# A change to a kernel

A Trainium2 kernel in Tile. Each change is traced through the code before it is run; then its result is given, and at the end why.

## The inputs

From the reference program:

~~~python
D_MODEL = 1024
BATCH = 1
SEQ = 256
DEPTH = 2
N_MIXERS = 2
EPS = 1e-6
A_HEADS = 16
A_GROUPS = 4
A_HEAD_DIM = 64
A_WIDTH = A_HEADS * A_HEAD_DIM
CMP_LEN = 32
CMP_STRIDE = 16
CMP_HIDDEN = 256
SLC_LEN = 64
SLC_TOP = 16
WIN = 512
Q_BLOCK = 64
A_KV_COLS = 6 * A_GROUPS * A_HEAD_DIM
A_SPLITS = (A_WIDTH, A_WIDTH + A_KV_COLS, A_WIDTH + A_KV_COLS + 3 * A_HEADS)
A_IN_COLS = 2 * A_WIDTH + A_KV_COLS + 3 * A_HEADS
B_HEADS = 8
B_QK_DIM = 128
B_V_DIM = 256
B_WIDTH = B_HEADS * B_V_DIM
B_QK_COLS = 2 * B_HEADS * B_QK_DIM
CONV_WIDTH = 4
CHUNK = 64
B_SPLITS = (B_QK_COLS, B_QK_COLS + B_WIDTH, B_QK_COLS + B_WIDTH + B_HEADS,
            B_QK_COLS + B_WIDTH + 2 * B_HEADS, B_QK_COLS + 2 * B_WIDTH + 2 * B_HEADS)
B_IN_COLS = B_QK_COLS + 3 * B_WIDTH + 2 * B_HEADS
kernel_name = 'nsa_mlstm_hybrid_block'
_drawn_inputs = setup_inputs
def setup_inputs(seed: int = 0) -> dict:
    key = jax.random.key(seed)
    ks = jax.random.split(key, 20)
    D = D_MODEL
    n_a = (DEPTH + 1) // 2
    n_b = DEPTH // 2
    def nrm(k, shape, s):
        return jax.random.normal(k, shape, jnp.float32) * s
    x = nrm(ks[0], (BATCH, SEQ, D), 1.0)
    c = nrm(ks[1], (BATCH, D), 1.0)
    ada_w = nrm(ks[2], (DEPTH, D, 3 * D), 0.3 * D ** -0.5)
    ada_b = nrm(ks[3], (DEPTH, 3 * D), 0.01)
    norm_g = 1.0 + nrm(ks[4], (DEPTH, D), 0.02)
    final_g = 1.0 + nrm(ks[5], (D,), 0.02)
    a_w_in = nrm(ks[6], (n_a, D, A_IN_COLS), D ** -0.5)
    a_cmp_pe = nrm(ks[7], (n_a, 2, CMP_LEN, A_HEAD_DIM), 0.1)
    a_cmp_w1 = nrm(ks[8], (n_a, 2, CMP_LEN * A_HEAD_DIM, CMP_HIDDEN), (CMP_LEN * A_HEAD_DIM) ** -0.5)
    a_cmp_b1 = nrm(ks[9], (n_a, 2, CMP_HIDDEN), 0.01)
    a_cmp_w2 = nrm(ks[10], (n_a, 2, CMP_HIDDEN, A_HEAD_DIM), CMP_HIDDEN ** -0.5)
    a_cmp_b2 = nrm(ks[11], (n_a, 2, A_HEAD_DIM), 0.01)
    a_w_out = nrm(ks[12], (n_a, A_WIDTH, D), A_WIDTH ** -0.5)
    b_w_in = nrm(ks[13], (n_b, D, B_IN_COLS), D ** -0.5)
    b_conv_w = nrm(ks[14], (n_b, CONV_WIDTH, B_QK_COLS), CONV_WIDTH ** -0.5)
    b_conv_b = nrm(ks[15], (n_b, B_QK_COLS), 0.01)
    b_i_bias = nrm(ks[16], (n_b, B_HEADS), 0.1)
    b_f_bias = jnp.linspace(3.0, 6.0, B_HEADS, dtype=jnp.float32)[None, :] + nrm(ks[17], (n_b, B_HEADS), 0.1)
    b_gate_b = jnp.stack([b_i_bias, b_f_bias], axis=1)
    b_head_g = 1.0 + nrm(ks[18], (n_b, B_WIDTH), 0.02)
    b_w_out = nrm(ks[19], (n_b, B_WIDTH, D), B_WIDTH ** -0.5)
    return {'x': x, 'c': c, 'ada_w': ada_w, 'ada_b': ada_b, 'norm_g': norm_g, 'final_g': final_g,
            'a_w_in': a_w_in, 'a_cmp_pe': a_cmp_pe, 'a_cmp_w1': a_cmp_w1, 'a_cmp_b1': a_cmp_b1,
            'a_cmp_w2': a_cmp_w2, 'a_cmp_b2': a_cmp_b2, 'a_w_out': a_w_out,
            'b_w_in': b_w_in, 'b_conv_w': b_conv_w, 'b_conv_b': b_conv_b, 'b_gate_b': b_gate_b,
            'b_head_g': b_head_g, 'b_w_out': b_w_out}
def setup_inputs(seed=0):
    import zlib
    import numpy as np
    out = dict(_drawn_inputs(seed))
    spreads = {}
    factors = {'ada_b': 8.0,
     'norm_g': 8.0,
     'final_g': 7.202,
     'a_cmp_pe': 7.765,
     'a_cmp_b1': 21.575,
     'a_cmp_b2': 42.338,
     'b_conv_b': 200.0,
     'b_head_g': 136.634}
    for name, (base, spread) in spreads.items():
        noise = np.random.default_rng([zlib.crc32(name.encode()), seed]).standard_normal(out[name].shape)
        drawn = base * np.exp(spread * noise) if base else spread * noise
        out[name] = jnp.asarray(drawn.astype(out[name].dtype))
    for name, factor in factors.items():
        out[name] = (out[name] * factor).astype(out[name].dtype)
    return out
~~~

## The kernel

This version passes the check below. Parts that the changes do not touch are left out, as marked.

~~~python
import numpy as np
import concourse.bacc as bacc
import concourse.bass as bass
import concourse.tile as tile
from concourse import mybir
from concourse.bass_utils import run_bass_kernel_spmd
F32 = mybir.dt.float32
F32R = mybir.dt.float32r
BF16 = mybir.dt.bfloat16
I32 = mybir.dt.int32
AF = mybir.ActivationFunctionType
OP = mybir.AluOpType
AX = mybir.AxisListType
P = 128
SEQ = 256
D = 1024
KC = D // P
SLOPES = [float(np.float32(2.0 ** (-8.0 * h / 16))) for h in range(1, 17)]
BIG = 1e32
class Kernel:
# ... lines 21 to 26 left out
    def bank(self, i):
        return self.pp.tile([P, 512], F32, name=self.nm("bank"), tag=f"b{i}", bufs=1)
    def T(self, pool, shape, dt=F32, tag=None, bufs=1):
        tag = tag or self.nm("one")
        return pool.tile(shape, dt, name=self.nm(tag), tag=tag, bufs=bufs)
    RAW = 10
# ... lines 33 to 35 left out
        self.queue, self.loaded, self.pos, self.rpos = [], 0, 0, 0
        self.homes, self.guests, self.guests_in = {}, {}, False
        self.raws, self.parts, self.used, self.live = {}, {}, set(), []
        self.explicit, self.spare = False, {}
        self.mpos, self.pending = 0, []
    def add(self, kind, shape, *pieces):
        self.queue.append((kind, shape, pieces))
# ... lines 43 to 55 left out
        kind, shape, pieces = self.queue[self.loaded]
# ... lines 57 to 63 left out
            raw = self.pw.tile([P, 1024], F32, name=self.nm("raw"), tag="raw", bufs=self.RAW)
# ... lines 65 to 73 left out
        self.raws[self.loaded] = v
        self.loaded += 1
    def take_raw(self, count):
        self._load()
        out = []
        for _ in range(count):
            while self.queue[self.rpos][0] is not None:
                self.rpos += 1
            n = self.rpos
            self.rpos += 1
            while n >= self.loaded:
                self._load_one()
            out.append(self.raws.pop(n))
            self.used.add(n)
        return out
# ... lines 89 to 126 left out
        raw = self.raws.pop(m)
        hi, lo = self.part_tiles(m)
# ... lines 129 to 143 left out
        self.parts[m] = hi, lo
# ... lines 145 to 154 left out
    def split_next(self):
        self.hi_next()
        self.lo_next()
# ... lines 158 to 164 left out
        for _ in range(3):
# ... lines 166 to 169 left out
    def rms_rsqrt(self, ss, n, bias=None):
        nc, pc = self.nc, self.pc
        bias = self.eps if bias is None else bias
        S = lambda tag: self.T(pc, [P, 2], tag=tag, bufs=2)[:, :n]
        s, v, y, a = S("rq_s"), S("rq_v"), S("rq_y"), S("rq_a")
        nc.scalar.activation(s, ss, AF.Sqrt, scale=1.0 / D, bias=bias)
# ... lines 176 to 181 left out
    def ada_rows(self, bank, raws, n=512, blocks=None):
        nc = self.nc
        w = int(raws[0].shape[2])
        per = int(raws[0].shape[1])
        for b in blocks or range(n // w):
            for k in range(2):
                for j in range(4):
                    kc = 2 * j + k
                    nc.tensor.matmul(
                        bank[32 * j : 32 * j + 32, b * w : b * w + w], self.crep[:, kc], raws[(b * KC + kc) // per][:, kc % per],
                        start=(k == 0), stop=(k == 1), tile_position=(0, 32 * j),
                    )
# ... lines 194 to 196 left out
            tc.tile_pool(name="pc", bufs=1) as self.pc,
            tc.tile_pool(name="pw", bufs=1) as self.pw,
            tc.tile_pool(name="pp", bufs=1, space=bass.MemoryType.PSUM) as self.pp,
        ):
            with tc.tile_pool(name="p1", bufs=1) as self.p1:
                self.setup()
                self.layer1()
            with tc.tile_pool(name="p2", bufs=1) as self.p2:
                self.layer2()
    def warm(self, n, i=7):
        b = self.bank(i)
        for _ in range(n):
            self.nc.tensor.matmul(b, self.still[:, 0:P], self.still, start=True, stop=True)
# ... lines 210 to 220 stand in the diff
        for a in range(2):
# ... lines 222 to 224 left out
        nc.vector.memset(still, 0.0)
# ... lines 226 to 240 stand in the diff
        self.w2v = self.T(self.p1, [P, 2, 64])
# ... lines 242 to 255 left out
        for a in range(2):
            g.iota(self.dc[:, a].rearrange("p i g s -> p (i g) s"), pattern=[[0, 16], [-16, 16]], base=P * a - 31, channel_multiplier=1, allow_small_or_imprecise_dtypes=True)
            for i in range(4):
# ... lines 259 to 265 stand in the diff
        self.identb = self.T(pc, [P, P], BF16)
        self.selh = self.T(pc, [P, 8], F32R)
        g.tensor_copy(self.mask, m32)
# ... lines 269 to 274 left out
        self.prc, self.pra, self.prb = prc, pra, prb
    def small_loads(self):
# ... lines 277 to 286 left out
        self.small.append((self.prb[80:96], row(t["b_head_g"][0])))
        for j in range(2):
            self.small.append((self.b1bc[64 * j : 64 * j + 64], t["a_cmp_b1"][0, j].partition_broadcast(64)))
        self.small.append((self.b2v, t["a_cmp_b2"][0, 1].partition_broadcast(P)))
# ... lines 291 to 296 stand in the diff
        self.stream_init()
        win = t["a_w_in"][0]
        def rows_stream(kk):
            for kind in "qs" if kk < KC - 1 else "sq":
                c0, c1 = (0, 1024) if kind == "q" else (1024, 1792)
# ... lines 302 to 313 stand in the diff
            self.add("s", [P, kn, n], (lambda v: v, winr[:, k0 : k0 + kn, c0 : c0 + n]))
# ... lines 315 to 333 left out
    def first_phase(self, place):
        nc, pc, p1, ident = self.nc, self.pc, self.p1, self.ident
# ... lines 336 to 339 left out
        pca = self.pca = self.T(pc, [P, 96])
        nc.vector.tensor_copy(pca[:, 0:32], bt[:, 0:32])
        self.crep = self.T(pc, [P, KC, 32])
# ... lines 343 to 370 stand in the diff
        def transposed(kc, n, b):
# ... lines 372 to 394 left out
        bank, raws = self.bank(7), self.take_raw(2)
# ... lines 396 to 399 left out
        self.ada_rows(bank, raws, SEQ, (1,))
        A = self.T(pc, [P, 512], tag="adaA", bufs=2)
# ... lines 402 to 408 stand in the diff
        self.guests_in = True
        for n in range(2):
            nc.scalar.activation(*copies[n], AF.Copy)
        rest(0, h32)
        nc.vector.tensor_copy(*copies[3])
# ... lines 414 to 430 stand in the diff
                elif not n:
                    self.mpos = max(place[kk]) + 1
                    self.split_next()
                elif n == 17:
                    self.evac_cmp(acc[4:6])
    def evac_cmp(self, accs):
        nc, p1 = self.nc, self.p1
        self.E, self.F = [], {}
        for n, acc in enumerate(accs):
            E = self.T(p1, [P, 4, 17, 8], tag="tz", bufs=2)
            self.E.append(E)
            nc.vector.memset(E[:, :, 16], 0.0)
            src = acc.rearrange("p (c x r) -> p c r x", c=2, r=2)
            for half in range(2):
# ... lines 445 to 455 stand in the diff
        src = [acc[64 * half : 64 * half + 64].rearrange("p (c k) -> p c k", c=2) for half in range(2)]
        sl = lambda t, h, half: t[64 * h : 64 * h + 64, half::2, br * SEQ : br * SEQ + SEQ]
        for half in range(2):
            nc.scalar.activation(sl(KH, half, half), src[half], AF.Copy)
# ... lines 460 to 464 left out
    def gemm_tok(self, out, wh, wl, kk, a, first, last):
# ... lines 466 to 469 left out
        nc.tensor.matmul(out, self.hl[:, kk, sl], wh, start=False, stop=last, skip_group_check=True)
    def nsa(self, acc):
        nc, t, p1, pc, ident = self.nc, self.t, self.p1, self.pc, self.ident
        KH = self.KH = self.T(p1, [P, 4, 512], F32R, tag="KH")
# ... lines 474 to 480 stand in the diff
            q = self.T(p1, [P, 4, SEQ], F32R, tag="Q", bufs=4)
            parts = []
            for half in range(2):
                src = acc[i][64 * half : 64 * half + 64].rearrange("p (c k) -> p c k", c=2)
                hi = q[64 * half : 64 * half + 64, half::2]
                lo = q[64 - 64 * half : 128 - 64 * half, half::2]
                parts.append((lo, src, hi))
            sc = -0.125 / SLOPES[i]
# ... lines 489 to 527 left out
        self.dup_split((KH, KL), 1, b7)
        self.split_next()
        bg = [self.bank(4), self.bank(6)]
# ... lines 531 to 538 stand in the diff
        hidden(2)
        vg_block(2)
        self.split_next()
        self.S(0)
# ... lines 543 to 560 left out
        nc.scalar.activation(h2, h2, AF.Tanh, scale=0.7978845608028654)
        self.hi_next()
        vs_block(b7, 1)
        nc.scalar.activation(V[0].rearrange("p a k -> p (a k)"), b7, AF.Copy)
        nc.vector.scalar_tensor_tensor(h1, h2, 1.0, h1, op0=OP.add, op1=OP.mult)
        self.lo_next()
        self.scaled(0, 1)
# ... lines 568 to 573 stand in the diff
            nc.tensor.transpose(b[:, k * P : k * P + P], h1[:, k * P : k * P + P], ident)
# ... lines 575 to 579 left out
        for k in range(2):
# ... lines 581 to 600 stand in the diff
            sl = slice(32 * g, 32 * g + 32)
            nc.vector.scalar_tensor_tensor(Vc[sl, g], kb[sl, 64:128], 0.5, self.b2v[sl], op0=OP.mult, op1=OP.add)
# ... lines 603 to 624 stand in the diff
            b = self.bank(3)
            for i in range(4):
                nc.tensor.transpose(b[:, i * P : i * P + P], St[i // 2][:, i % 2, a * P : a * P + P], ident)
# ... lines 628 to 634 stand in the diff
        self.split_next()
        self.softmax(2, (1,))
        z = self.z_steps(1)
# ... lines 638 to 642 left out
        nc.vector.tensor_tensor(Tf, Tf, mn.unsqueeze(2).to_broadcast([P, 32, 16]), op=OP.subtract)
        self.go(z, 8)
# ... lines 645 to 662 stand in the diff
            for i in (0, 1):
                for a in range(2):
                    nc.tensor.transpose(b[:, i * SEQ + a * P : i * SEQ + a * P + P], Pc[a][:, 4 * (2 * i2 + i) : 4 * (2 * i2 + i) + 4].rearrange("p g s -> p (g s)"), ident)
            nc.scalar.activation(PcT[:, 2 * i2 : 2 * i2 + 2].rearrange("p i k -> p (i k)"), b, AF.Copy)
        cmp_transposed(0)
        self.softmax(3, (0,))
        self.scaled(2, 1)
# ... lines 670 to 757 stand in the diff
            yh, yl = rows(k)
            sl = slice(a * P, a * P + P)
            for m, (l, w) in enumerate(((yh, wh), (yh, wl), (yl, wh))):
# ... lines 761 to 772 left out
        self.go(k, 4)
        nc.scalar.activation(self.T(pc, [P, 1]), self.eps, AF.Sqrt)
# ... lines 775 to 780 stand in the diff
            next(steps, None)
    def z_steps(self, n):
        nc, p1 = self.nc, self.p1
        if n == 0:
            self.zs = self.T(p1, [P, 4, 2, SEQ], tag="xT")
        b = self.zbank = self.bank(4)
        for k in range(2):
            hi, lo = self.take()
            for i in range(2):
                for k4 in range(4):
                    sl = slice(k4 * 256 + i * P, k4 * 256 + i * P + P)
                    last = k == 1 and k4 == 3
                    self.gemm_ws(b[:, i * 256 : i * 256 + 256], hi[:, sl], lo[:, sl], 4 * k + k4, first=(k == 0 and k4 == 0 and i == 0), last=last)
                    yield
    def z_tanh(self, n):
        self.zb[n] = self.T(self.p1, [P, 2, SEQ], tag="zb")
        self.nc.scalar.activation(self.zb[n], self.zbank.rearrange("p (i k) -> p i k", i=2), AF.Tanh, scale=0.5)
# ... lines 798 to 817 stand in the diff
        raws = self.take_raw(4)
        bank = self.bank(bi)
        self.ada_rows(bank, raws)
        yield
# ... lines 822 to 828 stand in the diff
        i, gp = n // 2, n % 2
        Q, KH, KL = self.Q[i], self.KH, self.KL
        bx, by = self.bank(0), [self.bank(1 + j) for j in range(2)]
# ... lines 832 to 853 left out
    def softmax(self, n, chunks=range(2)):
        _, mn, sm = self.st[n]
        for a in chunks:
            for j in range(2):
                for br in range(2):
                    v = self.probs(n, j, br, a)
                    self.nc.scalar.activation(v, v, AF.Exp, bias=mn[:, a, br, j : j + 1], scale=-1.0, accum_out=sm[:, a, br, j : j + 1])
    def factors(self, n):
        nc, p1 = self.nc, self.p1
        i, gp = n // 2, n % 2
        sm = self.st[n][2]
        f = self.T(p1, [P, 2, 2, 2], tag="f", bufs=3)
        nc.vector.tensor_scalar(f, sm, 1e-30, None, op0=OP.max)
        nc.vector.reciprocal(f, f)
        nc.vector.tensor_tensor(f, f, self.G.rearrange("p a (b g i) -> p a b g i", b=3, g=4)[:, :, 1:3, 2 * gp : 2 * gp + 2, i], op=OP.mult)
        self.f[n] = f
    def scaled(self, n, j):
# ... lines 871 to 877 stand in the diff
            self.scaled(n, j)
    def T_pair(self, n, j, branches=range(2)):
        nc, p1 = self.nc, self.p1
        for br in branches if not isinstance(branches, int) else (branches,):
            b = self.bank(5 + br)
            for k in range(3):
                nc.tensor.transpose(b[:, k * P : k * P + P], self.st[n][0][j][:, br, k * P : k * P + P], self.ident)
            pt = self.PT[n, j, br] = self.T(p1, [P, 384], tag="PT", bufs=4)
            nc.scalar.activation(pt, b[:, 0:384], AF.Copy)
    def PV(self, n):
        nc = self.nc
        i, gp = n // 2, n % 2
        if gp == 0:
# ... lines 891 to 897 stand in the diff
                    g = 2 * gp + j
                    oo = o[64 * j : 64 * j + 64, P * k : SEQ]
                    rhs = self.PT[n, j, br][:, 0:256] if k == 0 else self.PT[n, j, br][:, 256:384]
# ... lines 901 to 904 left out
    def gated(self, i, step=None):
        nc = self.nc
        if step != 1:
            self.y = self.T(self.p1, [P, 2, SEQ], tag="y32", bufs=2)
            nc.vector.tensor_tensor(self.y, self.ob.rearrange("p (c k) -> p c k", c=2), self.zs[:, i], op=OP.mult)
        if step != 0:
            q = self.Q[i]
            nc.scalar.activation(q[:, 0:2], self.y, AF.Copy)
            nc.vector.tensor_sub(q[:, 2:4], self.y, q[:, 0:2].bitcast(F32))
    def stream_rest(self):
# ... lines 915 to 918 left out
            self.gate_stream(0, n)
# ... lines 920 to 933 stand in the diff
        self.first = len(self.queue)
# ... lines 935 to 955 left out
        self.wo_stream(wo, 8, 16)
# ... lines 957 to 968 stand in the diff
            self.add(None, [P, 2, 512], (lambda v: v, src))
    def gate_sums(self, n, bias, ones, out, bi):
        nc = self.nc
        acc, src = self.T(self.pc, [P, 512], tag="adaA", bufs=2), bias[:, 512 * n : 512 * n + 512]
        raws = self.take_raw(4)
        for kc in range(KC):
            nc.vector.scalar_tensor_tensor(acc, raws[kc // 2][:, kc % 2], self.crep[:, kc, 0:1], src, op0=OP.mult, op1=OP.add)
            src = acc
        parts = [self.T(self.p2, [P, 512], F32R, tag="conv", bufs=2) for _ in range(2)]
        nc.scalar.activation(parts[0], acc, AF.Copy)
        nc.vector.tensor_sub(parts[1], acc, parts[0].bitcast(F32))
        bank = self.bank(bi)
# ... lines 981 to 999 stand in the diff
            yh, yl = rows(k)
            sl = slice(a * P, a * P + P)
            for m, (l, w) in enumerate(((yh, wh), (yh, wl), (yl, wh))):
# ... lines 1003 to 1005 left out
        self.held = getattr(self, "held", [])
# ... lines 1007 to 1028 left out
    def residual(self, pool, gate, a, c0, c1, out, g=None):
# ... lines 1030 to 1033 left out
        (g or nc.vector).tensor_tensor(self.x[:, a, c0:c1], self.x[:, a, c0:c1], tmp, op=OP.add)
    def boundary(self):
        self.turn()
# ... lines 1037 to 1042 stand in the diff
        def hi(n):
            if self.first + n not in self.parts:
                half_made[n] = self.make_hi(self.first + n)
        def lo(n):
# ... lines 1047 to 1051 left out
        held = {}
# ... lines 1053 to 1060 left out
        def scale(a):
# ... lines 1062 to 1064 left out
        h32 = {}
# ... lines 1066 to 1071 left out
        def modulate(a):
            for k4 in range(2):
                b, h = h32[a, k4]
                for k in range(4):
                    kc = 4 * k4 + k
                    c = self.cols1[kc // 2]
                    sh, sc = c[:, kc % 2 : kc % 2 + 1], c[:, 2 + kc % 2 : 3 + kc % 2]
                    if k4:
                        nc.vector.tensor_scalar(h[:, k], b[:, k * P : k * P + P], sc, sh, op0=OP.mult, op1=OP.add)
                    else:
                        nc.scalar.activation(h[:, k], b[:, k * P : k * P + P], AF.Identity, bias=sh, scale=sc)
        def rounded(a):
            for k4 in range(2):
                hh = self.hh[:, 4 * k4 : 4 * k4 + 4, a * P : a * P + P]
# ... lines 1086 to 1092 left out
        def products(out, blocks, a, n, ms=range(3)):
            per = 1024 // n
# ... lines 1095 to 1100 left out
        held[2] = self.take()
        for n in range(4):
            self.T_pair(7, n // 2, n % 2)
            if n < 2:
                self.split_next()
            last(n % 2, n // 2, [2])
        for k in range(3, 8):
# ... lines 1108 to 1113 stand in the diff
        for a in range(2):
# ... lines 1115 to 1118 left out
        for half in range(2):
# ... lines 1120 to 1135 stand in the diff
        modulate(0)
# ... lines 1137 to 1142 left out
        first = [(3 * n, self.take(hold=n > 0)) for n in range(3)]
# ... lines 1144 to 1160 left out
        w.append((4, self.take(hold=True)))
# ... lines 1162 to 1174 left out
        per = 1024 // n
        held = []
# ... lines 1177 to 1197 left out
    def layer2(self):
# ... lines 1199 to 1208 stand in the diff
        def values(a, hs, src):
            nc.scalar.activation(V[:, a, hs, 0:256], src, AF.Copy)
            for j, h in enumerate(range(8)[hs]) if isinstance(hs, slice) else ((None, hs),):
# ... lines 1212 to 1230 left out
        rows = self.T(p2, [8, 9, SEQ], tag="QK")
        gi, xf, e, u, sp, d, ones, Fc, M = [rows[:, n] for n in range(9)]
# ... lines 1233 to 1274 left out
        last = nc.scalar.activation(M, M, AF.Exp, scale=-1.0)
        b = self.bank(2)
        for a in range(2):
# ... lines 1278 to 1284 stand in the diff
            acc = self.T(p2, [P, 2, SEQ], tag="conv", bufs=2)
# ... lines 1286 to 1386 left out
        rows = lambda k: (yh[:, k], yl[:, k])
        def wide_bs():
            return [self.bank(4 + a) for a in range(2)]
        def project(parts):
            for a, c0, c1, out in self.out_proj(pieces, 16, parts, rows, True):
# ... lines 1392 to 1399 left out
                ss = self.T(p2, [P, 2], tag="ss", bufs=5)
# ... lines 1401 to 1419 left out
                else:
                    for os in (slice(0, 512), slice(512, D)):
# ... lines 1422 to 1434 stand in the diff
                y = ys.pop(0)
# ... lines 1436 to 1457 left out
    def gemm_ws(self, out, wh, wl, kk, first, last, skip=True):
# ... lines 1459 to 1462 left out
    def ada_cols(self, raws, g0, b0, s0, s, bi, tag, w):
        nc, pca = self.nc, self.pca
        n = 2 * w * P
        bank = self.bank(bi)
        self.ada_rows(bank, raws, n)
        A = self.T(self.pc, [P, 512], tag="adaA", bufs=2)
        nc.vector.tensor_copy(A[:, :n], bank[:, :n])
        return self.ada_sums(A, g0, b0, s0, s, bi, tag, w)
    def ada_sums(self, A, g0, b0, s0, s, bi, tag, w, full=False):
        nc, pca = self.nc, self.pca
        n = 2 * w * P
# ... lines 1474 to 1485 stand in the diff
    for name, a in arrays.items():
        t[name] = nc.dram_tensor("in_" + name, a.shape, F32, kind="ExternalInput").ap()
    t["out"] = nc.dram_tensor("out", (1, SEQ, D), F32, kind="ExternalOutput").ap()
# ... lines 1489 to 1496 left out
~~~

## The check

Each version is built for the chip and then run in the instruction-level simulator with its race detector on. The run must end, and the outputs must be finite and agree with the reference within bounds. A version can fail by a data race, a semaphore race, a deadlock, NaN or inf, wrong values, a read of memory that it has not written, or a refusal by the build. The simulator fills memory that was never written with NaN and refuses most reads of bytes that still belong to an earlier tile. Tile gives a tile its slot at its first write; tiles of one tag take their slots in the order in which the code first writes them, while other ready work may be reordered; a deadlock over slots is found when the kernel is built.

## Change 1, to the kernel above

~~~diff
--- before.py
+++ after.py
@@ -210,11 +210,12 @@
     def setup(self):
         nc, t, pc = self.nc, self.t, self.pc
         self.x = self.T(pc, [P, 2, D])
-        self.hh = self.T(pc, [P, KC, SEQ], F32R)
-        self.hl = self.T(pc, [P, KC, SEQ], F32R)
+        self.hbuf = self.T(pc, [P, 2 * KC * SEQ + 80], F32R)
+        self.h_views(0)
         xr = t["x"][0].rearrange("(a p) d -> p a d", p=P)
         row = lambda ap: ap.rearrange("(a p) -> a p", p=P)
-        prc = self.T(self.p1, [32, P])
+        first = self.T(self.p1, [P, 512], tag="first")
+        prc = first[0:32, 0:P]
         nc.sync.dma_start(prc[0:8], row(t["c"][0]))
         nc.scalar.dma_start(prc[8:16], row(t["norm_g"][0]))
         nc.scalar.dma_start(prc[16:32], row(t["ada_b"][0, 0:2048]))
@@ -226,15 +227,12 @@
         self.warm(9)
         self.eps = self.T(pc, [P, 1])
         g.memset(self.eps, 1e-6)
-        pra = self.T(self.p1, [57, P])
-        prb = self.T(self.p1, [96, P])
+        pra, prb = first[0:57, P : 2 * P], first[0:96, 2 * P : 3 * P]
         self.ident = self.T(pc, [P, P])
         g.memset(self.ident, 0.0)
         g.affine_select(self.ident, self.ident, pattern=[[-1, P]], compare_op=OP.not_equal, fill=1.0, base=0, channel_multiplier=1)
-        self.sel = self.T(pc, [P, P])
-        g.memset(self.sel, 0.0)
-        for j in range(4):
-            g.memset(self.sel[32 * j : 32 * j + 1], 1.0)
+        self.ones = self.T(pc, [P, P], F32R)
+        g.memset(self.ones.bitcast(F32), 1.0)
         self.b1bc = self.T(self.p1, [P, 256])
         self.b2v = self.T(self.p1, [P, 64])
         self.w2k = self.T(self.p1, [P, 2, 2, 64])
@@ -259,7 +257,7 @@
                 for gg in range(4):
                     g.tensor_scalar(self.dc[:, a, i, gg], self.dc[:, a, i, gg], SLOPES[gg * 4 + i], None, op0=OP.mult)
             g.affine_select(self.dc[:, a].rearrange("p i g s -> p (i g) s"), self.dc[:, a].rearrange("p i g s -> p (i g) s"), pattern=[[0, 16], [-16, 16]], compare_op=OP.is_ge, fill=BIG, base=P * a - 31, channel_multiplier=1)
-        m32 = self.T(self.p1, [P, P])
+        m32 = first[:, 3 * P :]
         g.memset(m32, 0.0)
         g.affine_select(m32, m32, pattern=[[1, P]], compare_op=OP.is_ge, fill=-1e30, base=0, channel_multiplier=-1)
         self.mask = self.T(pc, [P, P], BF16)
@@ -291,6 +289,9 @@
         for j in range(2):
             self.small.append((self.w2k[:, :, j], t["a_cmp_w2"][0, 0].rearrange("(a p) d -> p a d", p=P)))
         self.small.append((self.w2v, t["a_cmp_w2"][0, 1].rearrange("(a p) d -> p a d", p=P)))
+    def h_views(self, c0):
+        n = KC * SEQ
+        self.hh, self.hl = (self.hbuf[:, c0 + n * m : c0 + n * m + n].rearrange("p (k t) -> p k t", k=KC) for m in range(2))
     def layer1(self):
         nc, t, pc, p1 = self.nc, self.t, self.pc, self.p1
         ident = self.ident
@@ -302,12 +303,15 @@
                 self.add(kind, [P, c1 - c0], (lambda v: v, win[kk * P : kk * P + P, c0:c1]))
             return [len(self.queue) - 2, len(self.queue) - 1]
         place = []
+        homes = {1: ("Q", "Q"), 3: ("KH", "KL"), 5: ("Q", "Q"), 7: ("KH",)}
         for kk in range(KC):
-            self.cols_stream(0, kk, P)
-            if kk:
-                tag, bufs = {3: ("KH", 1), 4: ("KL", 1), 7: ("KH", 1)}.get(kk, ("Q", 4))
+            if kk == 0:
+                self.cols_stream(0, 0, P)
+            for m, tag in enumerate(homes.get(kk, ())):
+                if not m:
+                    self.cols_stream(0, P * kk, P * len(homes[kk]))
                 for n in range(2):
-                    self.homes[len(self.queue) - 2 + n] = tag, n if bufs == 1 else 0, bufs
+                    self.homes[len(self.queue) - 2 * len(homes[kk]) + 2 * m + n] = (tag, 0, 4) if tag == "Q" else (tag, n, 1)
             place.append(rows_stream(kk))
         winr = win.rearrange("(k p) m -> p k m", p=P)
         def cols_block(k0, kn, c0, n):
@@ -343,28 +347,32 @@
         nc.vector.tensor_copy(self.crep, pca[:, 0:8].unsqueeze(2).to_broadcast([P, 8, 32]))
         nc.vector.tensor_scalar(pca[:, 24:32], pca[:, 24:32], 1.0, None, op0=OP.add)
         xT = self.T(p1, [P, KC, SEQ], tag="xT")
-        ss = self.T(p1, [P, 2], tag="ss2")
+        ss = self.T(p1, [P, 56], tag="ss2")[:, 0:2]
         nc.scalar.activation(ss[:, 0:1], self.eps, AF.Sqrt)
         xn = [self.T(p1, [P, D], tag=tag) for tag in ("KH", "KL")]
+        self.T(p1, [P, 64])
         for a in range(2):
             nc.scalar.activation(xn[a], self.x[:, a], AF.Square, accum_out=ss[:, a : a + 1])
         r = self.rms_rsqrt(ss, 2)
         for cs in (slice(0, P), slice(P, D)):
             nc.vector.tensor_scalar(xn[1][:, cs], self.x[:, 1, cs], r[:, 1:2], None, op0=OP.mult)
             nc.scalar.activation(xn[0][:, cs], self.x[:, 0, cs], AF.Copy, scale=r[:, 0:1])
-        def rows(kk):
+        def rows(w):
             bank = self.bank(7)
-            self.ada_rows(bank, self.take_raw(2), SEQ)
+            self.ada_rows(bank, self.take_raw(2 * w), SEQ * w)
             A = self.T(pc, [P, 512], tag="adaA", bufs=2)
-            nc.vector.tensor_copy(A[:, :SEQ], bank[:, :SEQ])
+            nc.vector.tensor_copy(A[:, : SEQ * w], bank[:, : SEQ * w])
             return A
-        def modulate(kk, A, lo=None):
-            cols = self.ada_sums(A, 8, 16, 24, kk, 7, "cols", 1)
-            nc.scalar.activation(self.hh[:, kk], xT[:, kk], AF.Identity, bias=cols[:, 0:1], scale=cols[:, 1:2])
+        def columns(kk, A, w=1):
+            cols = self.ada_sums(A, 8, 16, 24, kk, 7, "cols", w)
+            return [(cols[:, n : n + 1], cols[:, w + n : w + n + 1]) for n in range(w)]
+        def modulate(kk, cols, lo=None):
+            sh, sc = cols
+            nc.scalar.activation(self.hh[:, kk], xT[:, kk], AF.Identity, bias=sh, scale=sc)
             h32 = self.T(p1, [P, SEQ], tag="y32", bufs=2)
             if lo:
                 self.make_lo(*lo)
-            nc.vector.tensor_scalar(h32, xT[:, kk], cols[:, 1:2], cols[:, 0:1], op0=OP.mult, op1=OP.add)
+            nc.vector.tensor_scalar(h32, xT[:, kk], sc, sh, op0=OP.mult, op1=OP.add)
             return h32
         def rest(kk, h32):
             nc.vector.tensor_sub(self.hl[:, kk], h32, self.hh[:, kk].bitcast(F32))
@@ -402,7 +410,7 @@
         nc.vector.tensor_copy(A[:, :SEQ], bank[:, :SEQ])
         copies = [transposed(1, 2, self.bank(4))]
         parts = self.make_hi(place[0][0])
-        h32 = modulate(0, A, parts)
+        h32 = modulate(0, columns(0, A)[0], parts)
         copies.append(transposed(3, 2, self.bank(5)))
         copies.append(transposed(6, 2, self.bank(7)))
         copies.append(transposed(5, 1, b6[:, SEQ:]))
@@ -414,17 +422,21 @@
         self.make(place[0][1])
         nc.scalar.activation(*copies[2], AF.Copy)
         acc = self.acc = [self.bank(i) for i in range(7)]
+        cols = []
         for kk in range(KC):
             for n, _ in enumerate(proj(kk)):
                 if (kk, n) == (6, 34):
                     parameters()
                 if kk < KC - 1:
-                    if n == (9 if kk else 17):
-                        A = rows(kk + 1)
+                    w = 2 if kk < KC - 2 else 1
+                    if n == (9 if kk else 24) and kk % 2 == 0:
+                        A = rows(w)
                     elif n == (10 if kk else 18):
                         parts = self.make_hi(place[kk + 1][0])
-                    elif n == 22:
-                        h32 = modulate(kk + 1, A)
+                    elif n == (22 if kk else 31):
+                        if kk % 2 == 0:
+                            cols = columns(kk + 1, A, w)
+                        h32 = modulate(kk + 1, cols.pop(0))
                         self.make_lo(*parts)
                         rest(kk + 1, h32)
                         self.make(place[kk + 1][1])
@@ -445,11 +457,13 @@
                 for par in range(2):
                     dst = E[64 * par : 64 * par + 64, half::2, 0:16].rearrange("p c s u -> p c (s u)")
                     nc.scalar.activation(dst, src[64 * half : 64 * half + 64, :, par], AF.Copy)
-            self.embed(n, 0)
-    def embed(self, n, o):
+            self.embed(n, 0, nc.vector)
+        for n in range(2):
+            self.embed(n, 1, nc.gpsimd)
+    def embed(self, n, o, eng):
         F = self.F[n, o] = self.T(self.p1, [P, 8, 4, 16], tag="PT", bufs=4)
         pe = self.pca[:, 32 + 16 * n + 8 * o : 40 + 16 * n + 8 * o]
-        self.nc.vector.tensor_tensor(F.rearrange("p u g s -> p g s u"), self.E[n][:, :, o : 16 + o], pe.unsqueeze(1).unsqueeze(1).to_broadcast([P, 4, 16, 8]), op=OP.add)
+        eng.tensor_tensor(F.rearrange("p u g s -> p g s u"), self.E[n][:, :, o : 16 + o], pe.unsqueeze(1).unsqueeze(1).to_broadcast([P, 4, 16, 8]), op=OP.add)
     def dup_split(self, K, br, acc):
         nc = self.nc
         KH, KL = K
@@ -474,7 +488,7 @@
         KL = self.KL = self.T(p1, [P, 4, 512], F32R, tag="KL")
         V = self.V = [self.T(p1, [P, 2, SEQ]) for _ in range(2)]
         G = self.G = self.T(p1, [P, 2, 48])
-        self.gate0, self.cols1 = self.T(pc, [P, D], tag="gate"), []
+        self.gate0, self.cols1 = self.T(pc, [P, D], tag="gate"), {}
         Q = self.Q = []
         self.st, self.PT, self.f, self.zb = {}, {}, {}, {}
         def queries(i):
@@ -531,8 +545,6 @@
         vg_block(0)
         queries(2)
         hidden(1)
-        for n in range(2):
-            self.embed(n, 1)
         vg_block(1)
         self.split_next()
         queries(3)
@@ -568,6 +580,11 @@
         self.S(1)
         self.T_pair(0, 0)
         self.split_next()
+        Pc = [self.T(pc, [P, 16, 32], tag="adaA", bufs=2) for _ in range(2)]
+        for a in range(2):
+            nc.gpsimd.memset(Pc[a], 0.0)
+        g0 = self.gate_steps(0, 3)
+        self.go(g0, 1)
         z = self.z_steps(0)
         b = self.bank(3)
         for k in range(2):
@@ -581,20 +598,16 @@
             nc.vector.tensor_copy(hv[:, k, :, 0:16], bv[:, k, 1].rearrange("p (g s) -> p g s", g=4))
         self.T_pair(0, 1)
         self.go(z, 12)
+        self.go(g0, 1)
         self.softmax(1)
-        kb = self.bank(3)
+        kb = self.bank(7)
         for k in range(2):
             nc.tensor.matmul(kb[:, 0:64], self.w2k[:, k].rearrange("p a d -> p (a d)"), hk[:, k], start=(k == 0), stop=(k == 1))
         for k in range(2):
             nc.tensor.matmul(kb[:, 64:128], hv[:, k].rearrange("p g s -> p (g s)"), self.w2v[:, k], start=(k == 0), stop=(k == 1), skip_group_check=True)
-        kc = self.T(p1, [P, 4, 16])
-        nc.vector.tensor_scalar(kc.rearrange("p g s -> p (g s)"), kb[:, 0:64], 0.5, self.pca[:, 88:89], op0=OP.mult, op1=OP.add)
-        KcH = self.T(p1, [P, 4, 160], F32R, tag="tz", bufs=2)
-        KcL = self.T(p1, [P, 4, 160], F32R, tag="tz", bufs=2)
-        nc.gpsimd.memset(KcH.bitcast(F32), 0.0)
-        nc.gpsimd.memset(KcL.bitcast(F32), 0.0)
-        nc.vector.tensor_copy(KcH[:, :, 0:16], kc)
-        nc.vector.tensor_sub(KcL[:, :, 0:16], kc, KcH[:, :, 0:16].bitcast(F32))
+        kc = self.T(p1, [P, 4, 32])
+        nc.gpsimd.memset(kc, 0.0)
+        nc.vector.tensor_scalar(kc[:, :, 0:16], kb[:, 0:64].rearrange("p (g s) -> p g s", g=4), 0.5, self.pca[:, 88:89], op0=OP.mult, op1=OP.add)
         Vc = self.Vc = self.T(p1, [P, 4, 64])
         nc.gpsimd.memset(Vc, 0.0)
         for g in range(4):
@@ -603,22 +616,19 @@
         self.go(z, 4)
         self.z_tanh(0)
         self.z_out(0)
+        self.go(g0, 1)
         St = [self.T(p1, [P, 2, SEQ], tag="y32", bufs=2) for _ in range(2)]
-        KcHf = KcH.rearrange("p g x -> p (g x)")
-        KcLf = KcL.rearrange("p g x -> p (g x)")
         def cmp_scores(i2):
             b = self.bank(3)
             for i in (2 * i2, 2 * i2 + 1):
                 for g in range(4):
-                    for n, kf in enumerate((KcHf, KcLf)):
-                        nc.tensor.matmul(b[:, (i % 2) * SEQ : (i % 2) * SEQ + SEQ], kf[:, g * P : g * P + P], Q[i][:, g], start=(g == 0 and n == 0), stop=(g == 3 and n == 1))
+                    nc.tensor.matmul(b[32 * g : 32 * g + 32, (i % 2) * SEQ : (i % 2) * SEQ + SEQ], kc[:, g], Q[i][:, g].bitcast(F32), start=True, stop=True, tile_position=(0, 32 * g))
             nc.scalar.activation(St[i2].rearrange("p i k -> p (i k)"), b, AF.Copy)
         cmp_scores(0)
-        self.S(2)
         self.factors(1)
         self.scaled(1, 0)
+        self.S(2)
         cmp_scores(1)
-        self.scaled(1, 1)
         self.softmax(2, (0,))
         Tc = self.T(p1, [P, 2, 16, 16], tag="tz", bufs=2)
         def cmp_tokens(a):
@@ -628,7 +638,9 @@
             nc.vector.tensor_tensor(Tc[:, a].rearrange("p (i g) s -> p i g s", i=4), b.rearrange("p (i g s) -> p i g s", i=4, g=4)[:, :, :, 0:16],
                                     self.slc.unsqueeze(2).unsqueeze(3).to_broadcast([P, 4, 4, 16]), op=OP.mult)
         self.PV(0)
+        self.go(g0, 1)
         cmp_tokens(0)
+        self.scaled(1, 1)
         self.T_pair(1, 0)
         nc.scalar.dma_start(self.gate0, t["ada_b"][0:1, 2048:3072].partition_broadcast(P))
         cmp_tokens(1)
@@ -645,18 +657,17 @@
         self.T_pair(1, 1)
         nc.scalar.activation(Tf, Tf, AF.Exp, scale=-1.0)
         self.factors(2)
+        self.scaled(2, 0)
         nc.vector.tensor_reduce(mn, Tf, axis=AX.X, op=OP.add)
         nc.vector.tensor_scalar(mn, mn, 1e-30, None, op0=OP.max)
         nc.vector.reciprocal(mn, mn)
         nc.vector.tensor_tensor(mn.rearrange("p (a i g) -> p a i g", a=2, i=4), mn.rearrange("p (a i g) -> p a i g", a=2, i=4),
                                 G[:, :, 0:16].rearrange("p a (g i) -> p a i g", g=4), op=OP.mult)
-        Pc = [self.T(pc, [P, 16, 32], tag="adaA", bufs=2) for _ in range(2)]
         for a in range(2):
-            nc.gpsimd.memset(Pc[a], 0.0)
             nc.vector.tensor_tensor(Pc[a][:, :, 0:16], Tc[:, a], mn[:, 16 * a : 16 * a + 16].unsqueeze(2).to_broadcast([P, 16, 16]), op=OP.mult)
         self.go(z, 8)
         self.S(3)
-        self.scaled(2, 0)
+        self.go(g0, 1)
         PcT = self.PcT = self.T(p1, [P, 4, SEQ])
         def cmp_transposed(i2):
             b = self.bank(3)
@@ -670,88 +681,92 @@
         self.z_tanh(1)
         self.z_out(1)
         self.PV(1)
+        g1 = self.gate_steps(1, 3)
         self.gated(0, 0)
         self.T_pair(2, 0)
+        self.split_next()
         cmp_transposed(1)
-        g0 = self.gate_steps(0, 4)
-        self.go(g0, 1)
+        z = self.z_steps(2)
+        self.go(z, 4)
         self.T_pair(2, 1)
-        self.go(g0, 1)
         self.softmax(3, (1,))
+        self.factors(3)
         self.S(4)
         self.go(g0, 1)
-        self.factors(3)
         self.scaled(3, 0)
         self.softmax(4)
+        self.go(g1, 1)
+        self.go(z, 4)
         self.PV(2)
         self.scaled(3, 1)
         self.go(g0, 1)
-        g1 = self.gate_steps(1, 3)
-        self.go(g1, 2)
+        self.split_next()
+        self.go(g1, 1)
         self.T_pair(3, 0)
-        self.go(g1, 2)
-        self.split_next()
+        self.go(z, 4)
         self.T_pair(3, 1)
-        self.split_next()
         self.factors(4)
+        self.S(5)
         self.scaled(4, 0)
-        self.S(5)
         self.gated(0, 1)
         self.scaled(4, 1)
         self.softmax(5)
+        self.go(z, 4)
+        self.z_tanh(2)
+        self.go(g1, 1)
         self.PV(3)
         self.gated(1, 0)
-        z = self.z_steps(2)
-        self.go(z, 16)
+        self.z_out(2)
         self.split_next()
-        self.split_next()
-        self.z_tanh(2)
+        self.go(g1, 1)
         self.T_pair(4, 0)
-        self.z_out(2)
-        c0 = self.cols_steps(0, 3)
-        self.go(c0, 1)
+        z = self.z_steps(3)
+        self.go(z, 4)
+        self.T_pair(4, 1)
         self.factors(5)
+        self.S(6)
+        self.go(g1, 1)
         self.scaled(5, 0)
         self.scaled(5, 1)
-        self.T_pair(4, 1)
+        self.softmax(6)
+        c0 = self.cols_sums(0, 3)
         self.go(c0, 1)
-        self.S(6)
-        self.softmax(6)
+        self.go(z, 4)
+        self.PV(4)
+        self.go(g1, 1)
+        self.gated(1, 1)
+        self.go(g1, 1)
+        self.split_next()
         self.go(c0, 1)
-        self.PV(4)
-        self.gated(1, 1)
-        z = self.z_steps(3)
-        self.go(z, 8)
         self.T_pair(5, 0)
-        c1 = self.cols_steps(1, 3)
-        self.go(c1, 1)
+        self.go(z, 4)
+        self.T_pair(5, 1)
         self.factors(6)
+        self.S(7)
         self.scaled(6, 0)
         self.scaled(6, 1)
-        self.T_pair(5, 1)
-        self.go(c1, 1)
-        self.S(7)
         self.softmax(7)
-        self.go(c1, 1)
+        self.go(c0, 2)
+        self.go(z, 4)
+        self.z_tanh(3)
         self.PV(5)
-        self.split_next()
-        self.split_next()
-        self.go(z, 8)
-        self.z_tanh(3)
         self.T_pair(6, 0)
         self.z_out(3)
         self.gated(2)
-        c2 = self.cols_steps(2, 3)
-        self.go(c2, 1)
+        self.split_next()
+        self.go(c0, 1)
+        c1, c2 = self.cols_steps(1, 3), self.cols_sums(2, 6)
+        self.go(c1, 1)
         self.factors(7)
         self.scaled(7, 0)
         self.T_pair(6, 1)
+        self.scaled(7, 1)
+        self.go(c1, 1)
+        self.split_next()
         self.go(c2, 1)
-        self.split_next()
-        self.scaled(7, 1)
         self.PV(6)
+        self.go(c1, 1)
         self.go(c2, 1)
-        self.split_next()
         self.pieces = [[(512 * half, 512 * half + 512, self.bank(2 * a + half)) for half in range(2)] for a in range(2)]
         rows = lambda k: (Q[k // 2][:, k % 2], Q[k // 2][:, 2 + k % 2])
         def out_mm(k, wh, wl, a, c0, c1, out):
@@ -775,6 +790,7 @@
         self.split_next()
         k = part(1)
         self.go(k, 4)
+        self.go(c2, 3)
         self.split_next()
     def go(self, steps, n):
         for _ in range(n):
@@ -798,20 +814,46 @@
     def z_out(self, n):
         ih, gp = n // 2, n % 2
         self.nc.vector.scalar_tensor_tensor(self.zs[:, 2 * ih : 2 * ih + 2, gp], self.zb.pop(n), 1.0, self.zbank.rearrange("p (i k) -> p i k", i=2), op0=OP.add, op1=OP.mult)
+    def sums(self, acc):
+        g, kb = self.nc.vector, 0
+        for _ in range(4):
+            raw = self.take_raw(1)[0]
+            per, w = int(raw.shape[1]), int(raw.shape[2])
+            for k in range(per):
+                b, kc = divmod(kb, KC)
+                kb += 1
+                out, c = acc[:, w * b : w * b + w], self.crep[:, kc, 0:1]
+                if kc:
+                    g.scalar_tensor_tensor(out, raw[:, k], c, out, op0=OP.mult, op1=OP.add)
+                else:
+                    g.tensor_scalar(out, raw[:, k], c, None, op0=OP.mult)
+            yield
     def gate_steps(self, n, bi):
-        nc = self.nc
-        raws = self.take_raw(4)
-        bank = self.bank(bi)
-        self.ada_rows(bank, raws)
-        yield
-        A = self.T(self.pc, [P, 512], tag="adaA", bufs=2)
-        nc.scalar.activation(A, bank, AF.Copy)
+        nc, p1 = self.nc, self.p1
+        acc = self.T(p1, [P, 512], tag="acc" if n else "first")
+        yield from self.sums(acc)
+        parts = [self.T(p1, [P, 512], F32R, tag="tz", bufs=2) for _ in range(2)]
+        nc.scalar.activation(parts[0], acc, AF.Copy)
+        nc.vector.tensor_sub(parts[1], acc, parts[0].bitcast(F32))
         yield
         bank = self.bank(bi)
-        nc.tensor.matmul(bank, self.sel, A, start=True, stop=True)
+        for m, w in enumerate(parts):
+            nc.tensor.matmul(bank, self.ones, w, start=(m == 0), stop=(m == 1))
         yield
         g = self.gate0[:, 512 * n : 512 * n + 512]
         nc.vector.tensor_tensor(g, g, bank, op=OP.add)
+        yield
+    def cols_sums(self, s, bi):
+        nc, pca = self.nc, self.pca
+        acc = self.T(self.p1, [P, 512], tag="acc" if s % 2 else "first")
+        yield from self.sums(acc)
+        bank = self.bank(bi)
+        for k in range(4):
+            nc.tensor.matmul(bank[:, k : k + 1], acc[:, k * P : k * P + P], self.ones[:, 0:1].bitcast(F32), start=True, stop=True)
+        cols = self.cols1[s] = self.T(self.pc, [P, 4], tag="cols1", bufs=4)
+        nc.vector.tensor_tensor(cols[:, 0:2], bank[:, 0:2], pca[:, 72 + 2 * s : 74 + 2 * s], op=OP.add)
+        nc.vector.tensor_tensor(cols[:, 2:4], bank[:, 2:4], pca[:, 80 + 2 * s : 82 + 2 * s], op=OP.add)
+        nc.vector.tensor_tensor(cols[:, 2:4], cols[:, 2:4], pca[:, 64 + 2 * s : 66 + 2 * s], op=OP.mult)
         yield
     def cols_steps(self, s, bi):
         nc = self.nc
@@ -822,7 +864,7 @@
         A = self.T(self.pc, [P, 512], tag="adaA", bufs=2)
         nc.scalar.activation(A, bank, AF.Copy)
         yield
-        self.cols1.append(self.ada_sums(A, 64, 72, 80, s, bi, "cols1", 2))
+        self.cols1[s] = self.ada_sums(A, 64, 72, 80, 2 * s, bi, "cols1", 2)
         yield
     def S(self, n):
         nc, p1 = self.nc, self.p1
@@ -871,7 +913,8 @@
         for br in range(2):
             for a in range(2):
                 v = self.probs(n, j, br, a)
-                self.nc.vector.tensor_scalar(v, v, self.f[n][:, a, br, j : j + 1], None, op0=OP.mult)
+                g = self.nc.gpsimd if n else self.nc.vector
+                g.tensor_scalar(v, v, self.f[n][:, a, br, j : j + 1], None, op0=OP.mult)
     def finish(self, n):
         self.factors(n)
         for j in range(2):
@@ -891,7 +934,8 @@
             self.ob = self.bank(7)
         o = self.ob[:, gp * SEQ : gp * SEQ + SEQ]
         def compressed(gp):
-            nc.tensor.matmul(self.ob[:, gp * SEQ : gp * SEQ + SEQ], self.Vc[:, 2 * gp : 2 * gp + 2].rearrange("p g d -> p (g d)"), self.PcT[:, i], start=False, stop=True, skip_group_check=True)
+            for j in range(2):
+                nc.tensor.matmul(self.ob[64 * j : 64 * j + 64, gp * SEQ : gp * SEQ + SEQ], self.Vc[:, 2 * gp + j], self.PcT[:, i], start=False, stop=True, skip_group_check=True, tile_position=(0, 64 * j))
         for br in range(2):
             for k in range(2):
                 for j in range(2):
@@ -920,14 +964,14 @@
         for gp in range(2):
             self.gate_path(1, gp)
         for s in range(3):
-            self.cols_stream(1, s, 256)
+            self.cols_stream(1, 256 * s, 256)
         bw = t["b_w_in"][0].rearrange("(k p) m -> p k m", p=P)
         wo = t["a_w_out"][0]
         self.out1 = len(self.queue)
         for i in range(4):
             for gp in range(2):
                 self.add("s", [P, 1024], *[((lambda v, j=j: v[64 * j : 64 * j + 64]), wo[(8 * gp + 4 * j + i) * 64 : (8 * gp + 4 * j + i) * 64 + 64]) for j in range(2)])
-        self.cols_stream(1, 3, 256)
+        self.cols_stream(1, 768, 256)
         half = lambda c0, k: self.add("s", [P, 4, 256], (lambda v: v, bw[:, 4 * k : 4 * k + 4, c0 : c0 + 256]))
         unit = lambda c0: [half(c0, k) for k in range(2)]
         pair = lambda c0: [self.add("s", [P, 2, 512], (lambda v: v, bw[:, k : k + 2, c0 : c0 + 512])) for k in range(0, KC, 2)]
@@ -957,12 +1001,12 @@
     def wo_stream(self, wo, k0, k1):
         for k in range(k0, k1):
             self.add("s", [P, 1024], (lambda v: v, wo[k * P : k * P + P]))
-    def cols_stream(self, l, s, w):
+    def cols_stream(self, l, c0, w):
         ada = self.t["ada_w"][l].rearrange("(k p) m -> p k m", p=P)
         per = 1024 // w
         for b in range(2):
             for k in range(0, KC, per):
-                self.add(None, [P, per, w], (lambda v: v, ada[:, k : k + per, D * b + w * s : D * b + w * s + w]))
+                self.add(None, [P, per, w], (lambda v: v, ada[:, k : k + per, D * b + c0 : D * b + c0 + w]))
     def gate_stream(self, l, n):
         for j in range(4):
             src = self.t["ada_w"][l, 256 * j : 256 * j + 256, 2048 + 512 * n : 2560 + 512 * n].rearrange("(k p) m -> p k m", p=P)
@@ -981,19 +1025,6 @@
         for m, w in enumerate(parts):
             nc.tensor.matmul(bank, ones, w, start=(m == 0), stop=(m == 1))
         nc.scalar.activation(out[:, 512 * n : 512 * n + 512], bank, AF.Copy)
-    def gate_rows(self, l, n, out, bi):
-        nc = self.nc
-        raws = self.take_raw(4)
-        bias = self.T(self.pc, [1, 512], tag="adaA", bufs=2)
-        nc.scalar.dma_start(bias, self.t["ada_b"][l : l + 1, 2048 + 512 * n : 2560 + 512 * n])
-        bank = self.bank(bi)
-        self.ada_rows(bank, raws)
-        A = self.T(self.pc, [P, 512], tag="adaA", bufs=2)
-        nc.vector.tensor_copy(A, bank)
-        nc.vector.tensor_tensor(A[0:1], A[0:1], bias, op=OP.add)
-        bank = self.bank(bi)
-        nc.tensor.matmul(bank, self.sel, A, start=True, stop=True)
-        nc.vector.tensor_copy(out[:, 512 * n : 512 * n + 512], bank)
     def out_proj(self, pieces, N, parts, rows, pin=False):
         nc = self.nc
         def mm(k, wh, wl, a, c0, c1, out, pin=False):
@@ -1037,6 +1068,7 @@
         self.explicit = False
     def turn(self):
         nc, pc, p1, pieces = self.nc, self.pc, self.p1, self.pieces
+        self.h_views(80)
         halves = [slice(0, 512), slice(512, D)]
         ss = [self.T(pc, [P, 3], tag="ss", bufs=2) for _ in range(2)]
         half_made = {}
@@ -1108,6 +1140,8 @@
             held[k] = self.take(hold=True)
         self.PV(7)
         self.gated(3)
+        c3 = self.cols_sums(3, 6)
+        self.go(c3, 4)
         xn = {(a, half): self.T(p1, [P, 2, 384], tag="Pr", bufs=4).rearrange("p a b -> p (a b)")[:, 0:512] for a in range(2) for half in range(2)}
         for n in range(3):
             split(n)
@@ -1120,16 +1154,12 @@
             last(0, half, [6, 7])
         hi(3)
         square(0, 0)
-        bank = self.bank(6)
         square(0, 1)
-        self.ada_rows(bank, self.take_raw(4))
-        A = self.T(pc, [P, 512], tag="adaA", bufs=2)
-        nc.scalar.activation(A, bank, AF.Copy)
         for half in range(2):
             last(1, half, [4, 5])
         scale(0)
         lo(3)
-        self.cols1.append(self.ada_sums(A, 64, 72, 80, 3, 6, "cols1", 2))
+        self.go(c3, 1)
         transposed(0)
         for half in range(2):
             last(1, half, [6, 7])
@@ -1199,10 +1229,11 @@
         nc, t, pc, p2, ident = self.nc, self.t, self.pc, self.p2, self.ident
         pcb = self.pcb
         g = nc.gpsimd
+        den = self.T(p2, [P, 64])[:, 0:16].rearrange("p (a h) -> p a h", a=2)
         V = self.T(p2, [P, 2, 8, 258], F32R, tag="V")
         VL = [self.T(p2, [P, 2, 258], F32R, tag=f"num{h}") for h in range(8)]
         NUM = {}
-        den = self.T(p2, [P, 2, 8])
+        ss = self.T(p2, [P, 32])[:, 0:16].rearrange("p (a h) -> p a h", a=2)
         g.memset(V.bitcast(F32)[:, :, :, 256:258], 1.0)
         for h in range(8):
             g.memset(VL[h].bitcast(F32)[:, :, 256:258], 0.0)
@@ -1278,7 +1309,6 @@
             nc.tensor.transpose(b[:, 8 * a : 8 * a + 8], M[:, a * P : a * P + P], ident[:8, :8])
         nc.vector.tensor_copy(GF[:, 1].rearrange("p a h -> p (a h)"), b[:, 0:16])
         QK = self.T(p2, [P, 16, SEQ], tag="QK")
-        ss = self.T(p2, [P, 2, 8])
         def conv_unit(c):
             b = self.next_bank()
             self.ws_unit(b)
@@ -1422,13 +1452,11 @@
                         nc.scalar.activation(xo[:, a, os], xo[:, a, os], AF.Copy, scale=r)
                         nc.sync.dma_start(o[:, os], xo[:, a, os])
         self.gate1 = self.T(pc, [P, D], tag="gate")
-        ones = self.T(p2, [P, P], F32R)
         bias = self.T(p2, [P, D])
-        g.memset(ones.bitcast(F32), 1.0)
         g.memset(bias, 0.0)
         nc.gpsimd.dma_start(bias[0:1], t["ada_b"][1:2, 2048:3072])
         for n in range(2, 4):
-            self.gate_sums(n - 2, bias, ones, self.gate1, 6)
+            self.gate_sums(n - 2, bias, self.ones, self.gate1, 6)
             bs = wide_bs()
             tg = og_unit(bs)
             if n == 2:
@@ -1474,12 +1502,12 @@
         bank = self.bank(bi)
         for k in range(2 * w):
             nc.tensor.transpose(bank[:, k * P : k * P + P], A[:, k * P : k * P + P], self.ident)
-        cols = self.T(self.pc, [P, 2 * w], tag=tag, bufs=4)
+        cols = self.T(self.pc, [P, 4], tag=tag, bufs=4)[:, : 2 * w]
         rows = bank[:, :n].rearrange("p (k j) -> p k j", j=P) if full else bank[:, :n].rearrange("p (k j r) -> p k j r", j=4, r=32)[:, :, :, 0]
         nc.vector.tensor_reduce(cols, rows, axis=AX.X, op=OP.add)
         for b, c0 in ((0, b0), (1, s0)):
-            nc.vector.tensor_tensor(cols[:, w * b : w * b + w], cols[:, w * b : w * b + w], pca[:, c0 + w * s : c0 + w * s + w], op=OP.add)
-        nc.vector.tensor_tensor(cols[:, w : 2 * w], cols[:, w : 2 * w], pca[:, g0 + w * s : g0 + w * s + w], op=OP.mult)
+            nc.vector.tensor_tensor(cols[:, w * b : w * b + w], cols[:, w * b : w * b + w], pca[:, c0 + s : c0 + s + w], op=OP.add)
+        nc.vector.tensor_tensor(cols[:, w : 2 * w], cols[:, w : 2 * w], pca[:, g0 + s : g0 + s + w], op=OP.mult)
         return cols
 def build(nc, tc, arrays):
     t = {}
~~~

### Trace

1. Hunks in order.
 - setup: `hh`/`hl` become views of `hbuf` [P, 4176]; `prc`, `pra`, `prb`, `m32` become slices of tile `first` (p1); `sel` becomes `ones` F32R.
 - `h_views(c0)` is added.
 - layer1: `homes` pairs feature blocks, tags Q/KH/KL.
 - first_phase: `rows(w)`, `columns`, `modulate`; bank 7, tags adaA and cols; `ss2` is widened; a [P, 64] tile is never written.
 - evac_cmp: the second `embed` pair moves earlier, to GpSimd, tag PT.
 - nsa: `Pc` is early, `kb` moves to bank 7, `kc` is padded to 32, `cmp_scores` uses column tiles, and S/T_pair/PV/z/gate/cols are reordered.
 - `sums`, new `gate_steps`, `cols_sums`: tags first, acc, tz, cols1; banks 3 and 6. `cols1` is a dict.
 - `scaled` goes to GpSimd for n > 0; `compressed` is split in two.
 - cols_stream takes a column offset; gate_rows is removed; `turn` calls `h_views(80)` and uses c3.
 - layer2: `den`, `ss`, `ones` change place. ada_sums takes a column index.

2. `first` slices. `prc` is columns 0:128, `pra` 128:256, `prb` 256:384, `m32` 384:512. They are disjoint. Their last readers are the parameter transposes and `g.tensor_copy(self.mask, m32)`, all coded before `gate_steps(0, 3)` first writes the next tile of tag first. No reader comes after the slot changes hands. The attribute `self.first = len(self.queue)` is a different name.

3. Homes. kk=1 runs `cols_stream(0, 128, 256)`: per=4, so 4 raws. Indices are len-4+2m+n, with m, n in 0..1: all four, each `("Q", 0, 4)`. kk=3 gives KH halves 0,1 and KL halves 0,1. kk=5 gives four more Q. kk=7 has width 128, per=8, 2 raws, indices len-2+n in KH. The Q raws of kk=1 are read at kk=0 n=24 and depend on nothing in kk=5, so no slot cycle forms. `_load_one` is partly left out; the tuples keep their form.

4. First-phase loop. kk=0: n=24 calls `rows(2)`, `take_raw(4)`, `ada_rows` with n=512, w=256, giving 2 blocks. `raws[(b*8+kc)//4]` gives 0..3. Bank 7 is filled to exactly 512 columns. Block 1's start clears bits, not block 0's finished data. At n=31 `columns(1, A, 2)` transposes four blocks: columns 0,1 shift and 2,3 scale. The biases are `pca[:, 16+1:16+3]` and 24+1:24+3, the gain 8+1:8+3. Feature 2 pops the second pair at kk=1. kk=2 covers 3,4; kk=4 covers 5,6; kk=6 has w=1 and covers 7. Does `proj(0)` reach n=31? Its body is left out; the unchanged test `(6, 34)` expects more than 34 yields of the same generator.

5. `embed(n, 1)` on GpSimd. `E` and `pca` are SBUF, F is SBUF. `E[:, :, 16]` is set by the memset. Four F tiles fill PT's four slots; T_pair(0, 0) takes PT only after the hidden steps have read F. GpSimd cores stay on their own partitions here, so the cross-core staleness warning does not apply.

6. `cmp_scores`. The old operand placed group g's 16 columns at columns 32g of a 128-wide stationary. The new one puts `kc[:, g]`, [128, 32], at `tile_position=(0, 32 * g)`. Output partitions 32g match the column tile. Rows 16..31 of each group come from the zeros of `memset(kc, 0.0)`, so all of `b` is written. `Q` holds hi on one half and lo on the other, and kc is duplicated over both halves by w2k, so the full contraction restores the product. Both operands are F32. Per the Trainium skill's page "PSUM — Partial Sum Buffer", a start clears bank × quadrant bits only; every group here is a single matmul, so nothing is lost.

7. `kb` in bank 7: the shown reader of the prior tile (`V[0]` copy from `b7`) precedes it, and `ob` takes bank 7 in PV(0) after `kb` was read into kc and Vc.

8. `Pc` early takes both adaA slots. Does anything want adaA before `cmp_transposed(1)`? `gate_steps` no longer uses it, and `cols_steps(1, 3)` comes much later. Closed by `acc = self.T(p1, [P, 512], tag="acc" if n else "first")`.

9. Raw order. g0 advances before z(0), after z 12, after z_out(0), after PV(0): 4 raws. Then parts (after S(3)), matmul (after S(4)), add (after PV(2)): 7 steps. g1: after softmax(4), PV(2), z_tanh(2), z_out(2): 4 raws, all after g0's; then three steps. c0's first raw follows g1's fourth; its counts are 1+1+2, then the final step. c1 takes four only after c0's fourth. c2 then takes 1+1+2 and ends within `go(c2, 3)`. c3 takes four in turn. No stream steals another's raws.

10. Arithmetic of `sums`. Gate raws are [2, 512]: kb 0..7, b=0. Column raws are [4, 256]: kb 0..15, b=0 then 1. kc=0 overwrites by `tensor_scalar`, so stale acc is not read. `ones` contraction sums the partitions: replicated for the gate, one column per block for cols. Offsets 72+2s, 80+2s, 64+2s equal the old w*s with w=2; `cols_steps` now passes 2*s. The dict keys 0..3 meet `self.cols1[kc // 2]`.

11. Slots of acc, first and tz. first: g0, c0 (after g0's parts), c2 (after c0's last step). acc: g1, then c3. tz: E0, E1, Tc, then g0's parts pair, g1's parts pair and the `h32` tiles of `turn`; Tc's last reader, the Pc multiply, is coded before g0's fifth step. No cycle.

12. Banks. g0 writes bank 3 after S(4) and reads it after PV(2); between lie z (4), PV (7) and softmax, none on 3. g1's pair is adjacent apart from gated. c1's third step precedes `self.pieces`, which claims 0..3. c2 and c3 use 6 within one step.

13. Attention slots. Pr has 4 slots, two per n: S(4) follows T_pair(2, 1), S(5) follows T_pair(3, 1), S(6) follows T_pair(4, 1), S(7) follows T_pair(5, 1). PT: T_pair(n+1, 0) always follows PV(n). Each scaled(n, j) precedes its T_pair; factors(3) follows the second softmax(3). gated(2) follows z_out(3) and precedes PV(6), which renews `ob`. GpSimd `scaled` touches SBUF only.

14. z steps. z(2) runs 4+4, and its second `take` comes at the ninth step, after the second split; z(3) likewise. `zbank` is renewed after z_out(2).

15. Split count. From T_pair(2, 0) to `self.pieces` the old code has 8 split_next calls and the new has 6: z2 two, z3 two, output weights two instead of four. If `take` demanded prepared parts, the last output units in `turn` could lack them. The body of `take` is left out, so no failure follows from this. It stays an open risk.

16. `compressed` in halves: `Vc[:, 2 * gp + j]` writes rows 64j, tile (0, 64j), with start False as before. Same rows, same columns.

17. `h_views(80)`: the last column is 80+4096=4176, exactly hbuf's width. Layer 1's readers are coded before `turn`, and overlaps within one tile are tracked. Turn writes the new views through `self.hh` before layer 2 reads them.

18. Space: acc adds 2048 B and the small tiles a few hundred, tz gives back 768 B; the total cannot be formed. The unwritten [P, 64] tile has no reader; the Trainium skill does not say more. In layer2 `self.ones` replaces a local of the same content, F32R, set in setup.

19. Weighing. No fault follows from the printed lines. The open points are the two fewer splits (step 15), unseen home loading, and space. The riskiest new access is the reuse of tag first by g0's accumulator over the parameter and mask slices, closed by the early `g.tensor_copy(self.mask, m32)` and the parameter transposes. The forecast is a pass.

Verdict before the run: it passes the check (chance of passing: 77 in 100).

### Result

The version passed the check.

## Why change 1 passed

A near version deadlocked:

~~~text
DeadlockException: Deadlock detected!
Tile bank_444_2346 (needed by I-2347, InstMatmult from kernel.py::852) is waiting for a slot of tag 'b3' of pool 'pp' (bufs=1); all of that tag's slots are held by bank_442_2336.
Tile first_440_2322 (needed by I-2323, InstTensorScalarPtr from kernel.py::829) is waiting for a slot of tag 'first' of pool 'p1' (bufs=1); all of that tag's slots are held by first_393_2075.
[cut]
~~~

From that version to this one:

~~~diff
--- before.py
+++ after.py
@@ -755,4 +755,5 @@
         self.gated(2)
         self.split_next()
+        self.go(c0, 1)
         c1, c2 = self.cols_steps(1, 3), self.cols_sums(2, 6)
         self.go(c1, 1)
@@ -766,5 +767,4 @@
         self.PV(6)
         self.go(c1, 1)
-        self.go(c0, 1)
         self.go(c2, 1)
         self.pieces = [[(512 * half, 512 * half + 512, self.bank(2 * a + half)) for half in range(2)] for a in range(2)]
~~~

The easiest break is the hand-over of tag `first` in pool `p1` (one slot), from `cols_sums(0, 3)` to `cols_sums(2, 6)`. The fifth step of `c0` reads its `acc` in the matmuls on `bank(3)`. `self.go(c0, 1)` now stands before `self.go(c1, 1)` and before the first `self.go(c2, 1)`, so that read is coded before `c2` first writes tag `first`, and its bank 3 tile is taken and read before `c1` takes bank 3.

The near version ran that step after `c2` had started and after `c1`'s third step. Its message gives both waits: `first_440_2322`, needed by an InstTensorScalarPtr, likely `c2`'s `g.tensor_scalar`, waits for `first_393_2075`, likely `c0`'s accumulator. `bank_444_2346`, needed by an InstMatmult, likely `c0`'s column sum, waits on `b3` for `bank_442_2336`, likely `c1`'s transposes in `ada_sums`.

The link back is in the cut part: likely `c1`'s `tensor_reduce`, which frees that bank, stands behind `c2`'s blocked write on the Vector queue. The slot facts come from the message and the code; the rule that same-tag tiles are first written in code order comes from the stated check.

On a chip. No chip run of this version is shown, and a pass in the simulator leaves that open.

The trace in hindsight. The forecast was right. Step 11 decided it: "c2 (after c0's last step)" is the order that the near version lacked. Step 12 placed `c1`, `c2` and `c3` but not `c0`'s own use of bank 3; in the passing code it comes before `c1`'s. The 7 gate steps, 5 column steps, 8 against 6 splits, 4176 columns and 768 B recount.

Steps 3, 4, 5, 13 and 15 rested partly on left-out bodies (`_load_one`, `proj`, `hidden`, `S`, `take`). The pass settles for the simulator the open doubts on `proj(0)` reaching n=31, home loading, the two fewer splits and space. Step 19 named the mask slices as riskiest, an earlier hand-over of the same tag.

To carry over. When generator steps that accumulate in a one-slot tag are interleaved by hand, check that the last step reading the old accumulator is coded before the next stream's first write of that tag, above all where another stream takes the one-slot bank that this last step needs and the reader that frees that bank stands behind that write on its queue.
